# A change to a kernel

A Trainium2 kernel in raw Bass. Each change is traced through the code before it is run; then its result is given, and at the end why.

## The inputs

From the reference program:

~~~python
D_MODEL = 1024
BATCH = 1
SEQ = 256
DEPTH = 1
MIX_WIDTH = D_MODEL
MLSTM_WIDTH = MIX_WIDTH // 2
MLSTM_HEADS = 4
MLSTM_HEAD_DIM = MLSTM_WIDTH // MLSTM_HEADS
MLSTM_CHUNK = 128
MLSTM_M_INIT = -1e30
HYENA_WIDTH = MIX_WIDTH - MLSTM_WIDTH
HYENA_GROUPS = 4
HYENA_GROUP_DIM = HYENA_WIDTH // HYENA_GROUPS
HYENA_ORDER = 2
HYENA_DIRS = 2
HYENA_BANDS = 16
HYENA_EMB_DIM = 1 + 2 * HYENA_BANDS
HYENA_FILTER_HIDDEN = 64
HYENA_WINDOW_SHIFT = 0.05
HYENA_SLOW_DECAY = -math.log(1e-2) / 1.5
HYENA_FAST_DECAY = -math.log(1e-2) / 0.3
SHORT_CONV = 3
N_GATE_COLS = 4 * MLSTM_HEADS
PROJ_COLS = 4 * MLSTM_WIDTH + N_GATE_COLS + (HYENA_ORDER + 1) * HYENA_WIDTH
N_EXPERTS = 16
EC_CAPACITY_FACTOR = 2
EXPERT_FF = 2 * D_MODEL
RMS_EPS = 1e-6
DEPTH_2 = 2
CTX_LEN = 256
GRID_W = 64
HEAD_DIM = 64
NA_HEADS = 6
NA_WIN_ROWS = 8
NA_WIN_COLS = 16
GLA_HEADS = 4
GLA_DK = 32
GLA_DV = 64
GLA_RANK = 16
GLA_GATE_NORM = 16.0
GLA_CHUNK = 64
GQA_Q_HEADS = 6
GQA_KV_HEADS = 2
Q_BLOCK = 128
def setup_inputs(seed=0):
    out = dict(first_inputs(seed))
    for name, value in second_inputs(seed + 1).items():
        if name != "x":
            out[name + "_2"] = value
    return out
def setup_inputs(seed=0):
    import zlib
    import numpy as np
    out = dict(_drawn_inputs(seed))
    spreads = {}
    factors = {'g_mix': 4.938,
     'conv_qk_b': 23.071,
     'mlstm_norm_g': 8.0,
     'hy_freq': 3.54,
     'hyena_norm_g': 5.263,
     'g_ffn': 3.836,
     'g_final': 3.102,
     'ctx_2': 4.089,
     'b_ada_2': 5.517,
     'na_rpb_2': 64.0,
     'gla_wa2_2': 6.03,
     'gla_ba_2': 57.158,
     'gla_norm_w_2': 8.0,
     'gqa_qnorm_w_2': 8.0,
     'gqa_knorm_w_2': 8.0}
    for name, (base, spread) in spreads.items():
        noise = np.random.default_rng([zlib.crc32(name.encode()), seed]).standard_normal(out[name].shape)
        drawn = base * np.exp(spread * noise) if base else spread * noise
        out[name] = jnp.asarray(drawn.astype(out[name].dtype))
    for name, factor in factors.items():
        out[name] = (out[name] * factor).astype(out[name].dtype)
    return out
~~~

## The kernel

This version passes the check below. Parts that the changes do not touch are left out, as marked.

~~~python
from contextlib import ExitStack
import concourse.bass as bass
from concourse import mybir
import numpy as np
ALU = mybir.AluOpType
ACT = mybir.ActivationFunctionType
AX = mybir.AxisListType
F32 = mybir.dt.float32
P = 128
D = 1024
KD = D // P
T = 256
TT = T // P
W = 512
# ... lines 15 to 23 left out
LANES = 8
# ... lines 25 to 123 left out
def build(nc, I, out):
    ctx = ExitStack()
    with ctx:
        def sb(name, shape):
            return ctx.enter_context(nc.sbuf_tensor(name, shape, F32))
        def sem(name):
            return ctx.enter_context(nc.semaphore(name))
# ... lines 131 to 134 left out
        ring = sb("ring", [P, RING])
        par = sb("par", [P, n_cols])
        tab = sb("tab", [P, n_tab])
        XC = sb("XC", [P, KD, 2 * T])
# ... lines 139 to 161 left out
        def KS(o, which, n, k=1):
# ... lines 163 to 180 left out
        T1 = at(23600, 8 * T)
# ... lines 182 to 203 left out
        cpad = at(28324, KD, 32)
# ... lines 205 to 221 left out
        T2 = at(23600, 8 * T)
# ... lines 223 to 272 left out
        w_sum = [[at(9216 + 1024 * i, 4, T) for i in range(3)], [tabs(800, 4, T), tabs(1824, 4, T), XC[:, 0:4, T:2 * T]]]
# ... lines 274 to 285 left out
        def open_bank(pe, name, banks=ALL_BANKS):
            assert name not in place, name
            n = turn_of[banks] = turn_of.get(banks, -1) + 1
            b = banks[n % len(banks)]
            use = uses[b]
            uses[b] += 1
            place[name] = (b, use)
            if use:
                pe.wait_ge(free[b], use)
            return ps[b]
        def close_bank(ins, name):
            ins.then_inc(full[place[name][0]], 1)
        def read_bank(eng, name):
            b, use = place[name]
            eng.wait_ge(full[b], use + 1)
            return ps[b]
# ... lines 302 to 306 left out
            def step(ins, sem=None, frees=None):
                if frees is not None:
                    b, use = place[frees]
                    sem, value = free[b], use + 1
                else:
                    sem = sem or own
                    value = count(sem)
                ins.then_inc(sem, 1)
                eng.wait_ge(sem, value)
            def tell(sem):
                count(sem)
                eng.sem_inc(sem, 1)
# ... lines 319 to 326 left out
        landed = [sem(f"landed{i}") for i in range(LANES)]
# ... lines 328 to 358 left out
        (u_ready, lr_ready, zb_ready, abs_ready, log_ready, sums_ready, gsq_ready, gsqrt_ready,
         groot_ready, nm_ready, pe_ready, pn_ready, pt_ready, res_ready,
         mu_ready, cen_ready, csq_ready, lroot_ready, xhat_ready, sga_ready, hj_ready) = (
# ... lines 362 to 368 stand in the diff
        raw_cols, raw_ready = sem("raw_columns_ready"), sem("raw_operand_ready")
        raw_gate = sem("raw_gate_ready")
        late_used = sem("modulation_rows_added")
# ... lines 372 to 377 left out
        w_ada, w_in, w_out = I["w_ada"][0], I["w_in"][0], I["w_out"][0]
        def ada_slot(w, j):
            return w.rearrange("(k p) n -> p k n", p=P)[:, 2 * (j % 4):2 * (j % 4) + 2, 2048 * (j // 4):2048 * (j // 4) + 2048]
        column = {"q": 0, "k": 512, "v": 1024, "o": 1536, "x1": 2064, "x2": 2576, "z": 3088}
        ada_tiles = [(f"ada{j}", ada_slot(w_ada, j)) for j in range(12)]
        ada_tiles += [(f"ada{l}_{j}", ada_slot(I["w_ada_2"][l], j)) for l in range(2) for j in range((12, 4)[l])]
        stream, at_tile = ada_tiles[:4], 10
        for n, count in (("z", 0), ("x1", 0), ("q", 0), ("x2", 1), ("v", 1), ("o", 3), ("k", 4)):
            stream += [(n, cols(w_in, column[n], 512))] + ada_tiles[at_tile:at_tile + count]
            at_tile += count
        stream += [(f"out{j}", cols(w_out, 512 * j, 512)) for j in range(2)] + ada_tiles[at_tile:]
# ... lines 389 to 398 left out
        def row_before(i):
            return max([j for j in range(i) if row_buffer[j] == row_buffer[i]], default=None)
        n_before = len(stream)
        GROUPS = NE // 4
# ... lines 403 to 417 stand in the diff
            if st == C:
                part = slots[l]
            return lambda *names: [(f"{n}{'xc'[st]}{l}", part[n]) for n in names]
        slots, start = [{}, {}], 0
        for l, name, _, _, w, _, kt in context_blocks():
            slots[l][name] = I["context_weights"][start:start + P * kt * w].rearrange("(p k n) -> p k n", p=P, k=kt)
            start += P * kt * w
        c0, c1 = second(0, C), second(1, C)
        def two_parts(part, stage, name):
            return [(f"{stage}_a", part(name + "a")), (stage, part(name + "b"))]
        def four_parts(part, first, second, name):
            return [(stage, part(name + h)) for stage, h in zip((f"{first}_a", first, f"{second}_a", second), "abcd")]
# ... lines 430 to 439 left out
        CTX_STAGES += [(f"fr{j}", c0(f"fr{j}")) for j in range(11)] + [("mean1", []), ("var1", []), ("gates1", c1("gl_lr"))]
# ... lines 441 to 458 left out
        for s, (kind, i) in enumerate(STEPS):
            if kind == "down":
                g = i // 8
                for a in range(2):
                    stream.append((f"down{g}_{2 * (i % 8) + a}", I["w_down_slots"][2 * g + a, i % 8]))
            else:
                e = i // 2
                w = I["w_" + kind][0, e].rearrange("(h p s) n -> p h s n", p=P, s=2)
                stream += [(f"{kind}{e}_{h}", w[:, h]) for h in (2 * (i % 2), 2 * (i % 2) + 1)]
            if s in CTX_AT:
                stream += CTX_STAGES[CTX_AT[s]][1]
        n_moe = len(stream)
        for l in range(2):
            part = second(l, X)
# ... lines 473 to 481 stand in the diff
                if s in CTX_AT:
                    done.append(next(engine))
                    assert done[-1] == CTX_STAGES[CTX_AT[s]][0], (done[-1], CTX_STAGES[CTX_AT[s]])
            return run
        LEVELS = [256, 128, 64, 32, 16, 8, 4, 2, 1]
# ... lines 487 to 490 left out
        dead = {"ada0_9": 5120, "ada0_10": 0, "ada0_11": 16424}
        early |= {n: dead[name] for n, (name, _) in enumerate(stream) if name in dead}
        in_queries = [name for name, _ in stream].index("ada0_11")
        landing, count = [], [0] * LANES
        place_of, after = [], []
        top = 0
        for n, (name, src) in enumerate(stream):
            count[n % LANES] += 16
            landing.append(count[n % LANES])
            size = int(np.prod(src.shape[1:]))
            if n in early:
                place_of.append((early[n] + RING, early[n] + RING + size))
                after.append(n - LANES)
                continue
            if top + size > RING:
                top = 0
            over = [m for m in range(n) if place_of[m][0] < top + size and top < place_of[m][1]]
            place_of.append((top, top + size))
            after.append(max(over + [n - LANES]))
            top += size
        fi_slot = {(l, j): n for l in range(2) for j in range(11) for n, (name, _) in enumerate(stream) if name == f"fi{j}x{l}"}
# ... lines 512 to 518 stand in the diff
        def slot(n, src):
            b = int(np.prod(src.shape[2:]))
            if n in early:
                return at(early[n], int(np.prod(src.shape[1:])) // b, b)
            return ring[:, slice(*place_of[n])].rearrange("p (a b) -> p a b", b=b)
        freed = []
        ADA = [[("rows", "ada", j)] for j in range(4)] + [[("turn", "ada", 0)], [("sum", "ada", 1)], [("turn", "ada", 1)], [("sum", "ada", 2)]]
        ADA += [[("rows", "ada", 10)], [("rows", "ada", 11)]]
        ADA_GROUPS = [("ada", j) for j in range(3)] + [("ada0_", j) for j in range(3)] + [("ada1_", 0)]
        for g in range(3, 7):
            name, j = ADA_GROUPS[g]
            ADA += [[("rows", name, 4 * j), ("turn", *ADA_GROUPS[g - 1])]] + [[("rows", name, 4 * j + h)] for h in range(1, 4)]
        ADA += [[("turn", "ada1_", 0)]]
        LATE = {n: name for n, (name, _) in enumerate(stream) if name[:4] == "late"}
        late_sum, late_row = at(24064, 2048), at(26112, W)
# ... lines 534 to 536 left out
        def ada_steps(rows, turn, summed):
            at_step = [0]
            def take_steps(count=1):
                for _ in range(count):
                    for kind, name, j in ADA[at_step[0]]:
                        if kind == "rows":
                            rows(name, j)
                        elif kind == "turn":
                            turn(name, j)
# ... lines 546 to 549 left out
        def pe_second(pe, take, release, release_with, skip):
# ... lines 551 to 557 left out
            def project(item, spec, banks, parts=1, st=None, turn=None, kt=KD, between={}):
                held = {}
                for h in range(parts):
                    w = take(item if parts == 1 else item[:-2] + "abcd"[h] + item[-2:])
                    for name, regions in spec:
                        if h == 0:
                            held[name] = open_bank(pe, name, banks)
                        for r, (rows_, region) in enumerate(regions):
                            last = all(r2[1] <= rows_[0] or rows_[1] <= r2[0] for r2, _ in regions[r + 1:])
                            for kk in range(kt // parts):
                                k = h * (kt // parts) + kk
                                if turn is not None and name == spec[0][0] and r == 0:
                                    pe.wait_ge(u_ready[st], KD * turn + k + 1)
# ... lines 571 to 583 left out
            def rank_and_gate(l, N, banks, turn):
                w = take("gl_g" + N)
                b = open_bank(pe, "gl_lr" + N, banks)
                for k in range(KD):
                    pe.wait_ge(u_ready[X], KD * turn + k + 1)
# ... lines 589 to 684 left out
            def level(n, st, run, N, banks):
                m_ = LEVELS[n]
# ... lines 687 to 755 left out
            def context():
# ... lines 757 to 791 left out
                def turn(n):
# ... lines 793 to 876 left out
            def raw_tile(name, w, c, turn, ks=range(KD)):
                b = ps[place[name][0]] if ks[0] else open_bank(pe, name)
                for k in ks:
                    if turn == 0 and k < 4:
                        pe.wait_ge(y_evac, 2 * GROUPS + k + 1)
                    else:
                        pe.wait_ge(raw_ready, KD * turn + k - 3)
# ... lines 884 to 904 left out
            def late_rows(i):
                pe.wait_ge(late_used, SUMMED + 4 * i)
                b = open_bank(pe, f"late_row{i}")
                for g in range(4):
                    m = mm(b[32 * g:32 * g + 32, :], ones[:, 0:32], late_sum[:, W * g:W * g + W], start=True, stop=True)
                close_bank(m, f"late_row{i}")
            def late_turn(i):
                bank, use = place[f"late_row{i}"]
                pe.wait_ge(free[bank], use + 1)
                b = open_bank(pe, f"late_col{i}")
                for x in range(4):
                    m = mm(b[:, 4 * x:4 * x + 4], late_row[:, P * x:P * x + P], ident[:, 0:P:32], start=True, stop=True)
                close_bank(m, f"late_col{i}")
            def latent(l):
# ... lines 919 to 926 stand in the diff
                        level(n, X, 1 + l, N, GLA_BANKS)
# ... lines 928 to 943 left out
                def out_begun(m_):
                    if m_ == 0:
                        pe.wait_ge(o_ready, 2 * l + 2)
                        held["w"] = take("wo0" + N)
                    b = open_bank(pe, f"wo{m_}_{N}", SCORE_BANKS)
                    for k in range(5):
                        mm(b[:, 0:T], held["w"][:, k, P * m_:P * m_ + P], oT[X][:, k, :], start=(k == 0), stop=False)
# ... lines 951 to 971 left out
                def turn(n):
# ... lines 973 to 1051 left out
                def product(o, tokens_, weights, turn=None):
                    for k in range(4):
                        if turn is not None:
                            pe.wait_ge(u_ready[X], KD * (2 * l + 1) + turn + k + 1)
                        m = mm(o, tokens_[:, k, :], weights[:, k, :], start=(k == 0), stop=(k == 3))
                    return m
                def hidden_turned(j):
                    pe.wait_ge(blocks_made, 2 * order(l, j) + 2)
# ... lines 1060 to 1064 left out
                (U11, U12), (U21, U22) = [[U[:, 4 * k:4 * k + 4, P * t:P * t + P] for k in range(2)] for t in range(2)]
                S1, S2, S3, S4 = tok_sum
                for j in range(1, 11):
                    only = j == 1
                    take(f"fi{j}{N}")
                    (B11, T3), (B21, B22) = weight_blocks(l, j)
# ... lines 1071 to 1104 stand in the diff
                    b = open_bank(pe, f"fo{m_}_{N}")
                    if m_ == 0:
# ... lines 1107 to 1112 left out
                            m = mm(b[:, 0:T], w[:, k, 0:P], HID[:, k, :], start=False, stop=(k == 21))
                        close_bank(m, f"fo{m_}_{N}")
# ... lines 1115 to 1122 stand in the diff
                    raw_queries(1, mean)
                else:
# ... lines 1125 to 1130 left out
        def _(pe):
            mm = nc.tensor.matmul
            taken = [0]
            def take(name):
                n = taken[0]
                assert stream[n][0] == name, (stream[n][0], name)
                taken[0] += 1
                pe.wait_ge(landed[n % LANES], landing[n])
                return slot(n, stream[n][1])
            def skip(name):
                assert stream[taken[0]][0] == name
                taken[0] += 1
                freed.append((late_used, SUMMED + 1 + sum(s is late_used for s, _ in freed)))
            def release(ins):
                ins.then_inc(drained, 1)
                freed.append((drained, 1 + sum(s is drained for s, _ in freed)))
            def release_with(name):
                b, use = place[name]
                freed.append((full[b], use + 1))
# ... lines 1150 to 1185 left out
            def ada_sum(name, g):
                pe.wait_ge(late_used, (0, 8, SUMMED)[g])
# ... lines 1188 to 1721 left out
        def dve_mixers(dve, step, tell):
            v = nc.vector
            tt, ts, stt = v.tensor_tensor, v.tensor_scalar, v.scalar_tensor_tensor
# ... lines 1725 to 1743 left out
            for i in range(2):
# ... lines 1745 to 1747 left out
                bb, fr = hhp[0:64, 1 + i:2 + i], hhp[0:64, 0:1]
# ... lines 1749 to 1972 left out
        def dve_moe(dve, step, tell, ada, context):
            v = nc.vector
            tt, ts, stt = v.tensor_tensor, v.tensor_scalar, v.scalar_tensor_tensor
# ... lines 1976 to 2058 left out
        def act_second(act, step, tell):
            a = nc.scalar.activation
            def evac(name, dst, f=ACT.Copy, o=0, n=2 * T, width=P, frees=True, **kw):
                b = read_bank(act, name)
                src = b[0:width, o:o + n]
                if len(dst.shape) == 3:
                    src = src.rearrange("p (a b) -> p a b", a=dst.shape[1])
                step(a(dst, src, f, **kw), frees=name if frees else None)
# ... lines 2067 to 2165 left out
            def raw_operand(turn, m):
                act.wait_ge(res_ready[X], KD * turn + m + 1)
                if m == 0:
                    act.wait_ge(raw_cols, turn + 1)
# ... lines 2170 to 2179 left out
            def context():
# ... lines 2181 to 2291 left out
                keys_turned(1, N)
                yield "na_v1"
# ... lines 2294 to 2299 stand in the diff
                evac("gl_qk" + N, glqk[:, 0, :], n=T, frees=False, scale=32 ** -0.5)
                evac("gl_qk" + N, glqk[:, 1, :], o=T, n=T)
# ... lines 2302 to 2305 left out
                evac("gl_v" + N, glv)
                for n in range(2, 6):
                    level(n, X, 1 + l)
                evac("ga_q0" + N, gaq[:, 0:2, :])
                upper(X, N)
                evac("ga_q1" + N, gaq[:, 2, :], n=T)
# ... lines 2312 to 2350 left out
                def turned_hidden(j):
                    evac(f"fh{j}_{N}", HID[:, 2 * j:2 * j + 2, :])
                    tell(hj_ready[X])
                for j in range(1, 11):
                    b = read_bank(act, f"f1{j}_{N}")
                    step(a(first_copy, b[:, 0:T], ACT.Copy), p1_copied)
                    if j == 1:
                        for i in range(2):
                            act.wait_ge(raw_gate, 2 * l + i + 1)
                            step(a(rawt[:, i, :], rawt[:, i, :], ACT.Silu, bias=cc[:, i:i + 1]))
# ... lines 2361 to 2372 stand in the diff
                    remodulate(X, l, 1)
# ... lines 2374 to 2377 left out
            def first_modulation():
                root_table()
                for m in range(KD):
                    act.wait_ge(res_ready[X], m + 1)
                    step(a(T1[:, T * m:T * m + T], xT[:, m, :], ACT.Square), csq_ready[X])
# ... lines 2383 to 2394 left out
        def dve_second(dve, step, tell):
            v = nc.vector
            tt, ts, stt = v.tensor_tensor, v.tensor_scalar, v.scalar_tensor_tensor
# ... lines 2398 to 2491 left out
            def ahead_of(st, l, r):
# ... lines 2493 to 2497 left out
                step(ts(AB_[st], bias, ALPHA, None, ALU.mult))
            def raw_columns(l, r):
                ahead_of(X, l, r)
                step(tt(GA, A2[X], pc(f"ln{r + 1}_g_{l}", 0, 8), ALU.mult))
                step(ts(raw[:, :, T], GA, -1.0, None, ALU.mult))
                step(v.tensor_copy(raw[:, :, T + 1], B2[X]), raw_cols)
            def raw_value(name, i, scale, shift=None):
# ... lines 2505 to 2508 left out
                else:
                    step(stt(out=t, in0=shift, scalar=b[:, T:T + 1], in1=b[:, 0:T], op0=ALU.mult, op1=ALU.add))
                    step(tt(t, t, scale, ALU.mult))
                return b, t
            def raw_queries(l, scale, shift=None):
                for i in range(3):
                    b, t = raw_value(f"rq{i}x{l}", i, scale, shift)
                    step(ts(naq[:, i, :], t, b[:, T + 1:T + 2], 0.125, ALU.add, ALU.mult), frees=f"rq{i}x{l}")
# ... lines 2517 to 2520 left out
                    tell(raw_gate)
# ... lines 2522 to 2531 stand in the diff
                    if i == 0:
                        dve.wait_ge(sga_ready[X], 11 * l + 1)
                    step(stt(out=HID[:, i, :], in0=t, scalar=b[:, T + 1:T + 2], in1=rawt[:, i, :], op0=ALU.add, op1=ALU.mult),
                         frees=f"rb{i}{N}")
            def centre(st, l, r):
                dve.wait_ge(mu_ready[st], 2 * l + r + 1)
                for m in range(KD):
                    x = ctx_x[st][:, m, :]
                    step(tt(x, x, mu, ALU.subtract), cen_ready[st])
                if st == C:
                    ahead_of(st, l, r)
            def normed(st, l, r):
# ... lines 2544 to 2546 left out
                for m in range(KD):
# ... lines 2548 to 2551 left out
                    step(stt(out=x, in0=x, scalar=pc(f"ln{r + 1}_g_{l}", m), in1=rs2, op0=ALU.mult, op1=ALU.mult), xhat_ready[st])
            def carried(st, l, r):
                n = 2 * l + r
                for m in range(KD):
# ... lines 2556 to 2575 stand in the diff
                        pc("b_ada_1", 16 * i, 16).rearrange("p (g i) -> p g i", i=4), ALU.add), frees=f"late_col{i}")
            def context():
                N = "c0"
                step(ts(A2[C], mod2[:, 0, 8:16, C], 1.0, None, ALU.add))
# ... lines 2580 to 2665 left out
                for j in range(11):
                    if j == 10:
                        for m in range(KD):
                            residual(C, 0, f"fr{m // 2}_{N}", m, T * (m % 2), 40, m % 2 == 1)
                    yield f"fr{j}"
# ... lines 2671 to 2690 left out
            def latent(l):
                N = f"x{l}"
                if l == 0:
# ... lines 2694 to 2699 stand in the diff
                step(tt(qe, qe, bc(glqk[:, 0, :], 1, 2, T), ALU.mult), qe_ready)
                for n in range(3, 8):
# ... lines 2702 to 2719 left out
                for j in range(NU // 4 + 1):
# ... lines 2721 to 2744 left out
                    if j == 4:
                        step(stt(out=og[X], in0=og[X], scalar=pc(f"gla_norm_{l}"), in1=grt, op0=ALU.mult, op1=ALU.mult))
# ... lines 2747 to 2754 left out
                weight_sums(l, 1)
                normed(X, l, 0)
                (U11, U12), (U21, U22) = [[U[:, 4 * k:4 * k + 4, P * t:P * t + P] for k in range(2)] for t in range(2)]
                S1, S2, S3, S4 = tok_sum
                dve.wait_ge(u_ready[X], KD * (2 * l + 1) + 4)
                step(tt(S3, U11, U21, ALU.subtract), sums_made)
                dve.wait_ge(u_ready[X], KD * (2 * l + 1) + 8)
                step(tt(S1, U21, U22, ALU.add), sums_made)
                step(tt(S2, S1, U11, ALU.subtract), sums_made)
                step(tt(S4, U12, S2, ALU.subtract), sums_made)
                raw_gates(N)
                for j in range(1, 11):
                    n = order(l, j)
                    dve.wait_ge(p1_copied, n + 1)
                    b2, b1 = read_bank(dve, f"f2{j}_{N}"), read_bank(dve, f"f1{j}_{N}")
# ... lines 2770 to 2775 stand in the diff
                    step(tt(blocks[:, 1:4:2, :], bc(with_seventh, 1, 2, T), b3[:].rearrange("p (i t) -> p i t", i=2), ALU.add), blocks_made)
                    step(tt(with_sixth, with_sixth, b3[:, T:2 * T], ALU.add), frees=f"f3{j}_{N}")
                    b4 = read_bank(dve, f"f4{j}_{N}")
                    step(tt(blocks[:, 2, :], with_sixth, b4[:, 0:T], ALU.add), frees=f"f4{j}_{N}")
                    dve.wait_ge(sga_ready[X], 11 * l + j + 1)
                    if j > 1:
# ... lines 2782 to 2800 stand in the diff
                    raw_queries(1, rs2, mu)
                    carried(X, l, 1)
# ... lines 2803 to 2817 left out
        def pool_second(pool, step, tell):
            def levels(st, run, N):
                for n in range(8):
# ... lines 2821 to 2824 left out
                        else:
                            pool.wait_ge(lev_used, 7 * run + n - 1 - (n - 2 > 2))
# ... lines 2827 to 2839 stand in the diff
                pool.wait_ge(s_ww, 32 * (l + 1))
                step(nc.gpsimd.tensor_tensor(WW[:, 1:42, :], WW[:, 1:42, :], bc(tb2("neg_col"), 1, 41, 64), ALU.add), ww_ready)
                for n in range(NU):
                    pool.wait_ge(sums_inverted, NU * l + n + 1)
                    step(nc.gpsimd.tensor_scalar(Pr[n % 8], Pr[n % 8], sm[:, n % 8:n % 8 + 1], None, ALU.mult), pn_ready[X])
                for r in range(2):
# ... lines 2846 to 2853 stand in the diff
            context, first_modulation, latent = act_second(act, step, tell)
            act_moe(act, step, tell, act_mixers(act, step, tell), context)
# ... lines 2856 to 2871 left out
        def _(sp):
            for dst, src in ((hw1[0:33, :], I["hy_w1"][0]), (hfe[0:33, :], I["features"]), (hhp[0:64, 0:3], I["hy_cols"])):
                sp.dma_start(dst, src).then_inc(s_hid, 16)
            for dst, src in ((hw2[0:64, :], I["hy_w2"][0]), (w3[0:64, :], I["hy_w3"][0]), (par[:], I["params"])):
                sp.dma_start(dst, src).then_inc(s_fil, 16)
            def load(n):
                name, src = stream[n]
                if after[n] >= 0:
                    sp.wait_ge(*freed[after[n]])
                v = slot(n, src)
                sp.dma_start(v, src).then_inc(landed[n % LANES], 16)
            sp.dma_start(dlt, I["hy_deltas"].to_broadcast([P, 4 * W])).then_inc(s_dlt, 16)
            sp.dma_start(xT, I["xT"].rearrange("(k p) t -> p k t", p=P)).then_inc(s_x, 16)
            load(0)
            sp.dma_start(tab[:], I["tables1"]).then_inc(s_load, 16)
            for n in range(1, 4):
                load(n)
            sp.dma_start(bv, I["b_v"].to_broadcast([P, W])).then_inc(s_row, 16)
            sp.dma_start(bg, I["b_gates"].to_broadcast([P, NG])).then_inc(s_row, 16)
            sp.dma_start(wg, I["w_gates"].rearrange("p (k n) -> p k n", k=KD)).then_inc(s_row, 16)
            sp.dma_start(wr, I["w_router"].rearrange("p (k n) -> p k n", k=KD)).then_inc(s_row, 16)
            def load_row(i):
                if i < 2:
                    read_bank(sp, ("filt111", "kim11")[i])
                if row_before(i) is not None:
                    sp.wait_ge(late_used, row_before(i) + 1)
                sp.dma_start(row_place(i), modulation_row(i)).then_inc(row_landed(i)[0], 16)
            rows_behind = {"x1": range(6), "q": range(6, 10), "x2": range(10, 12)}
            for n in range(4, n_before):
                if stream[n][0] == "ada0_9":
                    sp.wait_ge(y_ready, 2)
                if stream[n][0] == "ada0_10":
                    read_bank(sp, "num111")
                if stream[n][0] == "ada0_11":
                    sp.wait_ge(p_ready, 1)
                load(n)
                for i in rows_behind.get(stream[n][0], ()):
                    load_row(i)
            sp.wait_ge(yh_ready, 2)
            sp.dma_start(XC[:, :, T:2 * T], I["ctxT"].rearrange("(k p) t -> p k t", p=P)).then_inc(s_x, 16)
            for n in range(n_before, len(stream)):
                if n == n_before:
                    sp.wait_ge(h_ready, 2)
                    sp.wait_ge(*freed[in_queries])
                if n == n_before + 6:
                    sp.wait_ge(ht_ready, 4)
                if n == n_before + 12:
                    sp.wait_ge(xs_ready, 8)
                    sp.wait_ge(ct_ready, 2)
# ... lines 2921 to 2927 stand in the diff
                    else:
                        sp.wait_ge(o_ready, 3)
                        bank, use = place["late_col2"]
                        sp.wait_ge(free[bank], use + 1)
                    for half in range(2):
                        src_ = bass.AP(I["rpb"].tensor, (l * 42) * P, [[1, 64], [P, 42 - half], [1, 64]])
                        sp.dma_start(WW[64 * half:64 * half + 64, half:42, :], src_).then_inc(s_ww, 16)
                load(n)
            for j in range(4):
                sp.wait_ge(out_ready, 2 * j + 2)
# ... lines 2938 to 2944 stand in the diff
        x = np.tile(np.asarray(x).reshape(-1), reps)
        return x.reshape(-1, P).T
    i = inputs
    b_in = np.asarray(i["b_in"])[0]
    by_tile = lambda w: np.ascontiguousarray(np.pad(w, ((0, 0), (0, 16))).reshape(KD, P, -1).transpose(1, 0, 2).reshape(P, -1))
    a["w_router"] = by_tile(np.asarray(i["w_router"])[0])
    a["w_gates"] = by_tile(np.asarray(i["w_in"])[0][:, 4 * W:4 * W + NG])
# ... lines 2952 to 2954 left out
    c2 = np.stack([c(i["c_2"]), c(i["c_ctx_2"])], -1).reshape(P, 16)
    parts.append(c2)
    two = {"gla_norm": ("gla_norm_w_2", 2), "qnorm": ("gqa_qnorm_w_2", 2), "knorm": ("gqa_knorm_w_2", 2), "gla_ba": ("gla_ba_2", 1)}
    for l in range(2):
        for n, _ in COLS2:
            src, reps = two.get(n, (n + "_2", 1))
            parts.append(c(np.asarray(i[src])[l], reps))
    a["params"] = np.ascontiguousarray(np.concatenate(parts, 1))
    a["tables1"], a["tables2"], a["tables3"] = tables()
    a["features"] = features()
    a["hy_cols"] = np.ascontiguousarray(np.stack([np.asarray(i[n])[0] for n in ("hy_freq", "hy_b1", "hy_b2")], 1))
    a["b_v"] = np.ascontiguousarray(b_in[None, 1024:1536])
    a["b_gates"] = np.ascontiguousarray(b_in[None, 2048:2064])
    rpb = np.asarray(i["na_rpb_2"])[:, :, 4:11, :].reshape(2, 42, 31)
    a["rpb"] = np.ascontiguousarray(np.pad(rpb, ((0, 0), (0, 0), (48, P - 79))))
    w = np.asarray(i["gla_wa2_2"])
    wa = np.stack([np.pad(w[:, d], ((0, 0), (16 * d, 16 - 16 * d), (0, 0))) for d in range(2)], 1)
    a["gla_wa2"] = np.ascontiguousarray(np.tile(wa.transpose(2, 0, 1, 3), (4, 1, 1, 1)))
    blocks = [np.asarray(i[key])[l].reshape(-1, P, np.asarray(i[key]).shape[2])[k:k + kt, :, c0:c0 + w].transpose(1, 0, 2).reshape(-1)
              for l, _, key, c0, w, k, kt in context_blocks()]
    a["context_weights"] = np.concatenate(blocks)
    w = np.asarray(i["w_down"])[0].reshape(NE // 2, 2, FF // 256, P, 2 * D)
# ... lines 2977 to 2982 stand in the diff
    a["ctxT"] = np.ascontiguousarray(np.asarray(i["ctx_2"])[0].T)
    return a
def kernel(**inputs):
# ... lines 2986 to 2994 left out
    return np.ascontiguousarray(r.results[0]["out"].T)[None]
~~~

## The check

Each version is built for the chip and then run in the instruction-level simulator with its race detector on. The run must end, and the outputs must be finite and agree with the reference within bounds. A version can fail by a data race, a semaphore race, a deadlock, NaN or inf, wrong values, a read of memory that it has not written, or a refusal by the build. The simulator fills memory that was never written with NaN and refuses most reads of bytes that still belong to an earlier tile.

## Change 1, to the kernel above

~~~diff
--- before.py
+++ after.py
@@ -362,7 +362,7 @@
             [sem(n + "_x"), sem(n + "_ctx")] for n in names.split())
         ww_ready, sums_inverted = sem("bias_masked"), sem("softmax_sums_inverted")
         six_ready = sem("six_tiles_summed")
-        sums_made, pool_sums = sem("weight_and_token_sums"), sem("weight_sums_by_pool")
+        sums_made = sem("weight_and_token_sums")
         p1_copied, blocks_made = sem("first_product_copied"), sem("gates_joined_and_hidden_by_token")
         gnorm_ready = sem("gqa_normed_x")
         ab_ready = sem("modulation_ready_ctx")
@@ -403,15 +403,13 @@
         UNITS = 8
         def second(l, st):
             wi, wo = I["w_in_2"][l], I["w_out_2"][l]
-            back = I["w_ffn_out_2"][l].rearrange("(k p) n -> p k n", p=P)
             part = {n: cols(wi, a, w) for n, a, w in
                     (("gl_g", 1664, 288), ("gl_lr", 1920, 32), ("gl_qkv", 1152, 512), ("gl_kv", 1280, 384), ("ga_q", 1952, 384),
                      ("ga_kv", 2336, 256), ("na_q", 0, 384), ("na_k", 384, 384), ("na_v", 768, 384))}
             part |= {"ga_k": cols(wi, 2336, P), "nv": I["w_values_2"][l].rearrange("(k p) n -> p k n", p=P)}
             part |= {f"wo{j}": cols(wo, 512 * j, 512) for j in range(2)}
             part |= {f"fi{j}": I["w_ffn_in_slots"][l, j] for j in range(11)}
-            part |= {f"fo{m}": back[:, :, P * m:P * m + P] for m in range(KD)}
-            part |= {f"fr{j}": back[:, 2 * j:2 * j + 2, :] for j in range(11)}
+            part |= {f"fo{m}": I["w_ffn_out_slots"][l, m] for m in range(KD)}
             part |= {n + "ab"[h]: src[:, 4 * h:4 * h + 4] for n, src in list(part.items()) if n[:2] not in ("fi", "fo", "fr") for h in range(2)}
             part |= {n + "abcd"[h]: cols(wi, a, w)[:, 2 * h:2 * h + 2] for n, a, w in
                      (("gl", 1152, 800), ("ga", 1952, 640), ("na_kv", 384, 768)) for h in range(4)}
@@ -473,9 +471,10 @@
             stream += part("na_q", "gl_g", "gl_qkv", "ga_q", "ga_k", "na_k", "nv", "wo0", "wo1")
             for j in range(11):
                 stream += part(f"fi{j}")
-                if l == 0 and 0 < j < 9:
-                    stream.append((f"late{j - 1}", ada_slot(I["w_ada_2"][1], j + 3)))
-            stream += part(*[f"fo{m}" for m in range(KD)])
+            for m in range(KD):
+                stream += part(f"fo{m}")
+                if l == 0:
+                    stream.append((f"late{m}", ada_slot(I["w_ada_2"][1], m + 4)))
         def stages_of(engine):
             done = []
             def run(s):
@@ -512,7 +511,7 @@
         def order(l, j):
             return 10 * l + j - 1
         def weights_summed(l, j):
-            return 24 * l + (2 if j == 1 else 2 * j + 4)
+            return 44 * l + (4 if j == 1 else 4 * j + 4)
         def weight_blocks(l, j):
             w = slot(fi_slot[l, j], stream[fi_slot[l, j]][1])
             return [[w[:, 4 * k:4 * k + 4, T * f:T * f + T] for f in range(2)] for k in range(2)]
@@ -919,8 +918,12 @@
                 N, bk = f"x{l}", MAIN_BANKS
                 if l == 0:
                     raw_queries(0)
+                if l:
+                    late_rows(2)
                 rank_and_gate(l, N, bk, 2 * l)
                 forget_gates(X, l, N, bk)
+                if l:
+                    late_turn(2)
                 whole(gla(X, l, N, bk))
                 def levels(*ns):
                     for n in ns:
@@ -1071,34 +1074,28 @@
                     T1, T2, T4 = w_sum[j % 2]
                     b = open_bank(pe, f"f1{j}_{N}")
                     product(b[:, 0:T], U11, B11, turn=0 if only else None)
-                    pe.wait_ge(sums_made, weights_summed(l, j) - 1)
+                    b2 = open_bank(pe, f"f2{j}_{N}")
+                    product(b2[:, 0:T], U12, B21, turn=4 if only else None)
+                    pe.wait_ge(sums_made, weights_summed(l, j) - 3)
                     if only:
-                        pe.wait_ge(sums_made, 24 * l + 3)
+                        pe.wait_ge(sums_made, 44 * l + 5)
                     close_bank(product(b[:, T:2 * T], S3, T3), f"f1{j}_{N}")
-                    b = open_bank(pe, f"f2{j}_{N}")
-                    product(b[:, 0:T], U12, B21, turn=4 if only else None)
-                    pe.wait_ge(sums_made, weights_summed(l, j))
+                    pe.wait_ge(sums_made, weights_summed(l, j) - 2)
                     if only:
-                        pe.wait_ge(sums_made, 24 * l + 5)
-                    close_bank(product(b[:, T:2 * T], S2, T2), f"f2{j}_{N}")
+                        pe.wait_ge(sums_made, 44 * l + 7)
+                    close_bank(product(b2[:, T:2 * T], S2, T2), f"f2{j}_{N}")
                     if j > 1:
                         hidden_turned(j - 1)
-                    if l == 0 and j in (6, 10):
-                        late_rows(1 + j // 10)
                     b = open_bank(pe, f"f3{j}_{N}")
-                    pe.wait_ge(pool_sums, 2 * order(l, j) + 1)
+                    pe.wait_ge(sums_made, weights_summed(l, j) - 1)
                     product(b[:, T:2 * T], S1, T1)
-                    pe.wait_ge(pool_sums, 2 * order(l, j) + 2)
+                    pe.wait_ge(sums_made, weights_summed(l, j))
                     close_bank(product(b[:, 0:T], U22, T4), f"f3{j}_{N}")
                     b = open_bank(pe, f"f4{j}_{N}")
                     if only:
-                        pe.wait_ge(sums_made, 24 * l + 6)
+                        pe.wait_ge(sums_made, 44 * l + 8)
                     close_bank(product(b[:, 0:T], S4, B22), f"f4{j}_{N}")
                     release_with(f"f4{j}_{N}")
-                    if l == 0 and j < 9:
-                        skip(f"late{j - 1}")
-                    if l == 0 and j == 7:
-                        late_turn(1)
                 pe.wait_ge(hj_ready[X], 10 * l + 9)
                 for m_ in range(KD):
                     w = take(f"fo{m_}{N}")
@@ -1115,8 +1112,12 @@
                     else:
                         close_bank(tile(b[:, 0:T], w, 0, HID, kt=22), f"fo{m_}_{N}")
                     release_with(f"fo{m_}_{N}")
-                    if l == 0 and m_ == 0:
-                        late_turn(2)
+                    if l == 0:
+                        skip(f"late{m_}")
+                    if l == 0 and m_ == 3:
+                        late_rows(1)
+                    if l == 0 and m_ == 4:
+                        late_turn(1)
                     if m_:
                         mean(1, m_ - 1)
                 if l == 0:
@@ -2294,6 +2295,8 @@
                 yield "state1"
             def latent(l):
                 N = f"x{l}"
+                if l:
+                    evac("late_row2", late_row)
                 gates(X, l, N)
                 forget_gates(X, l, N)
                 gate_logs(X, l)
@@ -2361,12 +2364,12 @@
                         tell(sga_ready[X])
                     else:
                         turned_hidden(j - 1)
-                    if l == 0 and j in (6, 10):
-                        evac(f"late_row{1 + j // 10}", late_row)
                     act.wait_ge(blocks_made, 2 * order(l, j) + 1)
                     step(a(sga[:, j % 2, :].rearrange("p (i t) -> p i t", i=2), blocks[:, 0:2, :], ACT.Silu))
                     tell(sga_ready[X])
                 turned_hidden(10)
+                if l == 0:
+                    evac("late_row1", late_row)
                 centred_squares(X, l, 1, N)
                 norm_root(X, l, 1, N)
                 if l == 0:
@@ -2522,10 +2525,12 @@
             def weight_sums(l, j):
                 n = fi_slot[l, j]
                 (B11, B12), (B21, B22) = weight_blocks(l, j)
-                T2 = w_sum[j % 2][1]
+                T1, T2, T4 = w_sum[j % 2]
                 dve.wait_ge(landed[n % LANES], landing[n])
                 step(tt(B12, B22, B12, ALU.subtract), sums_made)
                 step(tt(T2, B12, B11, ALU.add), sums_made)
+                step(tt(T1, B22, T2, ALU.subtract), sums_made)
+                step(tt(T4, B21, T2, ALU.subtract), sums_made)
             def raw_hidden(l, N):
                 for i in range(2):
                     b, t = raw_value(f"rb{i}{N}", 2 + i, rs2, mu)
@@ -2556,20 +2561,19 @@
                     x = ctx_x[st][:, m, :]
                     dve.wait_ge(u_ready[st], KD * (n + 1) + m + 1)
                     step(ts(x, x, ALPHA, AB_[st][:, m:m + 1], ALU.mult, ALU.add))
-            def late_half(i, k):
+            def late_slot(i):
                 n = next(n for n, name in LATE.items() if name == f"late{i}")
                 w = slot(n, stream[n][1])
-                c = cpad[:, 2 * (i % 4) + k, 0:1]
-                if k == 0:
-                    if i == 4:
-                        read_bank(dve, "late_row1")
-                    dve.wait_ge(landed[n % LANES], landing[n])
-                if i % 4 == 0 and k == 0:
-                    step(ts(late_sum, w[:, k, :], c, None, ALU.mult))
-                else:
-                    step(stt(out=late_sum, in0=w[:, k, :], scalar=c, in1=late_sum, op0=ALU.mult, op1=ALU.add))
-                if k:
-                    tell(late_used)
+                if i == 4:
+                    read_bank(dve, "late_row1")
+                dve.wait_ge(landed[n % LANES], landing[n])
+                for k in range(2):
+                    c = cpad[:, 2 * (i % 4) + k, 0:1]
+                    if i % 4 == 0 and k == 0:
+                        step(ts(late_sum, w[:, k, :], c, None, ALU.mult))
+                    else:
+                        step(stt(out=late_sum, in0=w[:, k, :], scalar=c, in1=late_sum, op0=ALU.mult, op1=ALU.add))
+                tell(late_used)
             def late_columns(i):
                 b = read_bank(dve, f"late_col{i}")
                 step(tt(mod2[:, 1, 16 * i:16 * i + 16, X].rearrange("p (g i) -> p g i", i=4), b[:, 0:16].rearrange("p (i g) -> p g i", g=4),
@@ -2694,6 +2698,8 @@
                     raw_queries(0, rs)
                     enlarge(X)
                 gate_sums(X, l)
+                if l:
+                    late_columns(2)
                 for n in range(3):
                     level(n, X, 1 + l)
                 dve.wait_ge(qe_exp, l + 1)
@@ -2770,6 +2776,8 @@
                     step(tt(with_sixth, first_copy, b2[:, T:2 * T], ALU.add))
                     step(tt(with_seventh, with_sixth, b1[:, T:2 * T], ALU.add), frees=f"f1{j}_{N}")
                     step(tt(blocks[:, 0, :], first_copy, b2[:, 0:T], ALU.add), frees=f"f2{j}_{N}")
+                    if j == 1:
+                        raw_hidden(l, N)
                     if j < 10:
                         weight_sums(l, j + 1)
                     b3 = read_bank(dve, f"f3{j}_{N}")
@@ -2782,19 +2790,15 @@
                         read_bank(dve, f"fh{j - 1}_{N}")
                     step(tt(hid_tok, sga[:, j % 2, :].rearrange("p (i t) -> p i t", i=2), blocks[:, 2:4, :], ALU.mult), blocks_made)
                     if j == 1:
-                        raw_hidden(l, N)
                         carried(X, l, 0)
-                    if l == 0 and 2 <= j < 10:
-                        late_half(j - 2, 0)
-                        late_half(j - 2, 1)
-                    if l == 0 and j == 7:
-                        late_columns(1)
-                if l == 0:
-                    late_columns(2)
                 if l == 0:
                     raw_columns(l, 1)
                 for m in range(KD):
+                    if l == 0:
+                        late_slot(m)
                     residual(X, l, f"fo{m}_{N}", m, 0, 40, True)
+                    if l == 0 and m == 5:
+                        late_columns(1)
                 centre(X, l, 1)
                 normed(X, l, 1)
                 if l == 0:
@@ -2827,13 +2831,6 @@
                     for x in range(2):
                         step(nc.gpsimd.tensor_tensor(hat[st][n % 2][:, x, :], ex[st][n % 2][:, x, :], glqk[:, x, :], ALU.mult),
                              lev_ready if x else None)
-            def weight_sums(l):
-                for j in range(1, 11):
-                    _, (B21, B22) = weight_blocks(l, j)
-                    T1, T2, T4 = w_sum[j % 2]
-                    pool.wait_ge(sums_made, weights_summed(l, j))
-                    step(nc.gpsimd.tensor_tensor(T1, B22, T2, ALU.subtract), pool_sums)
-                    step(nc.gpsimd.tensor_tensor(T4, B21, T2, ALU.subtract), pool_sums)
             levels(C, 0, "c0")
             for l in range(2):
                 levels(X, 1 + l, f"x{l}")
@@ -2846,8 +2843,6 @@
                     for k in range(1, 6):
                         pool.wait_ge(res_ready[X], KD * (2 * l + r + 1) + k + 1)
                         step(nc.gpsimd.tensor_tensor(six, six if k > 1 else xT[:, 0, :], xT[:, k, :], ALU.add), six_ready if k == 5 else None)
-                    if r == 0:
-                        weight_sums(l)
         @block.scalar
         def _(act):
             step, tell = chain(act, act_own)
@@ -2921,7 +2916,7 @@
                     sp.dma_start(arena[:, 0:n_tab2], I["tables2"]).then_inc(s_tab2, 16)
                     sp.dma_start(wa2, I["gla_wa2"]).then_inc(s_tab2, 16)
                     sp.dma_start(tab[:, 2 * P:2 * P + n_tab3], I["tables3"]).then_inc(s_tab2, 16)
-                if stream[n][0] in ("ga_kx0", "na_qx1"):
+                if stream[n][0] in ("ga_kx0", "nvx1"):
                     l = int(stream[n][0][-1])
                     if l == 0:
                         sp.wait_ge(x3_ready, KD)
@@ -2938,7 +2933,7 @@
                 sp.dma_start(out.rearrange("(k p) t -> p k t", p=P)[:, 2 * j:2 * j + 2], xT[:, 2 * j:2 * j + 2]).then_inc(s_out, 16)
             sp.wait_ge(s_out, 64)
 _DIRECT = ["w_ada", "w_in", "w_out", "hy_w1", "hy_w2", "hy_w3", "hy_deltas", "w_gate", "w_up",
-           "w_ada_2", "w_in_2", "w_out_2", "w_ffn_out_2"]
+           "w_ada_2", "w_in_2", "w_out_2"]
 def kernel_arrays(inputs):
     a = {n: np.ascontiguousarray(inputs[n]) for n in _DIRECT}
     def c(x, reps=1):
@@ -2977,6 +2972,8 @@
     a["w_down_slots"] = np.ascontiguousarray(w.transpose(0, 2, 3, 1, 4))
     w = np.asarray(i["w_ffn_in_2"]).reshape(2, KD, P, 2, 11, 256)
     a["w_ffn_in_slots"] = np.ascontiguousarray(w.transpose(0, 4, 2, 1, 3, 5)).reshape(2, 11, P, KD, 512)
+    w = np.asarray(i["w_ffn_out_2"]).reshape(2, 22, P, KD, P)
+    a["w_ffn_out_slots"] = np.ascontiguousarray(w.transpose(0, 3, 2, 1, 4))
     w = np.asarray(i["w_in_2"])
     a["w_values_2"] = np.ascontiguousarray(np.concatenate([w[:, :, 768:1152], w[:, :, 2464:2592]], 2))
     a["xT"] = np.ascontiguousarray(np.asarray(i["x"])[0].T)
~~~

### Trace

1. The hunks, in order:
- Semaphore `pool_sums` removed.
- `back`, `fr{j}` and strided `fo{m}` removed from `second`; `fo{m}` comes from `w_ffn_out_slots[l, m]`.
- Stream: `late0..7` move from behind `fi1..fi8` to behind `fo0..fo7` of layer 0.
- `weights_summed` goes from 24 to 44 per layer.
- PE: `late_rows(2)` and `late_turn(2)` move to `latent(1)`; f1/f2 are interleaved, f3 waits on `sums_made`; `skip`, `late_rows(1)` and `late_turn(1)` move into the fo loop.
- ACT: evacuations of `late_row1` and `late_row2` move.
- DVE: `weight_sums` makes T1 and T4; `late_half` becomes `late_slot`; `late_columns` moves; `raw_hidden` moves ahead of `weight_sums(l, 2)`.
- Pool: `weight_sums` removed.
- SP: the second WW load moves from `na_qx1` to `nvx1`.
- Host: `w_ffn_out_2` leaves `_DIRECT`; the slot array is added.

2. Is the new weight array shaped as the matmul reads it? The host reshapes to (2, 22, P, KD, P) and transposes by (0, 3, 2, 1, 4), giving (2, 8, 128, 22, 128). Index `[l, m]` gives [p, k, n], equal to the old `back[:, :, P*m:P*m+P]`. The read `w[:, k, 0:P]` is unchanged.

3. Does context still find `fr{j}`? `c0 = second(0, C)` replaces `part` by `slots[l]`, filled from `context_blocks()` and `I["context_weights"]`. The host packs those from `i[key]`, the inputs, not from `_DIRECT`. None of the removed entries served the context among the printed uses. The list inside `context_blocks` is left out.

4. Do stream order and `freed` agree? The stream has fi0..fi10, fo0, late0, fo1, late1, ..., fo7, late7. PE per trip does `take(fo m)`, `release_with(fo m)`, `skip(late m)`. That matches at m = 0, 4 and 7. `skip` appends `late_used` values SUMMED+1 to SUMMED+8, and `late_slot` tells once per slot, so late m reaches SUMMED+m+1.

5. Do the sum counts fit? For l = 0, j = 1, T3, T2, T1 and T4 are counts 1 to 4, and `weights_summed` is 4. Token sums S3, S1, S2, S4 are 5, 6, 7, 8, the values waited on (S1 is covered by the wait for 7). For j = 2 the four are 9 to 12, and 4*2+4 = 12. For j = 10 the last is 44. Layer 1 starts at 44. PE waits minus 3 for T3, minus 2 for T2, minus 1 for T1, and the full value for T4. All agree.

6. Can DVE overwrite T1 or T4 while PE reads them? `weight_sums(l, j+1)` writes the parity last used by j-1. DVE has already read f3 and f4 of j-1, so those products are finished. T1 and T4 have two SBUF inputs each, legal on VectorE. The fi slot is freed by `f4{j}`, behind PE's wait for the full sum count, so the DVE reads of B21 and B22 precede the reload.

7. Does opening f2 before closing f1 lock the banks? Openings run f1, f2, fh, f3, f4 per trip. If ALL_BANKS holds 8 banks, f2 of j reuses the bank of f3 of j-2, freed long before. At j = 1 DVE frees earlier raw tiles in `raw_gates` without needing f1. The open order of f1 and f2 is unchanged.

8. Does the moved `raw_hidden` stall? It waits `sga_ready` 11l+1. ACT's j = 1 trip waits for `raw_gate` and tells `sga_ready` before waiting on `blocks_made`, so DVE need not have reached f3. `with_sixth` and `with_seventh` are now live across it. The target `t` of `raw_value` is in left-out lines, so an alias cannot be tested.

9. The late chain in the fo loop. DVE does `late_slot(m)` then residual fo m. At m = 3 late_used reaches SUMMED+4. PE after fo3 runs `late_rows(1)`, which waits for that. DVE's `late_slot(4)` waits for `late_row1`, which is then full. ACT evacuates `late_row1` after `turned_hidden(10)`; PE's `late_turn(1)` after fo4 waits for that; DVE's `late_columns(1)` comes after residual fo5. PE needs nothing from m = 5 to finish `late_turn(1)`, so no cycle shows.

10. Could `mean(1, m)` hold a bank that the loop comes round to? `mean(1, 0)` follows fo1. After it come fo2, fo3, late_row1, fo4, late_col1, fo5, fo6, fo7: eight openings in ALL_BANKS, the eighth landing on the mean's bank if `mean(1, 0)` opened it and it too came from an eight-bank ALL_BANKS rotation. Then fo7 would wait for a bank that is freed only after fo7's residual. The bank set of `mean` is left out, so this stays an open risk.

11. The second half of late. PE in `latent(1)` waits SUMMED+8, reached at `late_slot(7)`. ACT's first latent act is `evac("late_row2", late_row)`; PE's `late_turn(2)` follows `forget_gates`; DVE's `late_columns(2)` follows `gate_sums`. The overwrite of `late_row` follows `late_rows(2)`, which PE issues after `late_turn(1)`. The Trainium skill's TensorE page says matmuls start and complete in program order, so the old row has been read.

12. Are late modulation columns early enough? `late_columns(1)` writes `mod2[:, 1, 16:32]`, used from layer 1's `raw_columns(1, 0)` and first residual on. `late_columns(2)` writes 32:48, used by `raw_columns(1, 0)` and for layer 1's second residual. Both are written earlier on the same DVE stream.

13. `late_sum` is `at(24064, 2048)`, columns 24064 to 26111, now live from the fo loop to `latent(1)`. T1 and T2 are `at(23600, 8 * T)`, 23600 to 25647, an overlap. `first_modulation` writes T1 with squares, but before layer 0's latent. Whether `centred_squares(X, 0, 1)` writes the same region is in left-out lines. If it did, every access would be ordered through `cen_ready` and the squares' own semaphore, and the result would be wrong modulation instead of a race. It is not shown.

14. The WW reload. SP waits at `nvx1` for `o_ready` 3 and the free of `late_col2`. The weights loaded ahead of it include `na_qx1`, `gl_gx1` and `gl_qkvx1`, so PE can reach `late_turn(2)` and DVE can free its bank. Left at `na_qx1`, the wait would have blocked `gl_g`; the move avoids that. Pool waits `s_ww` 64, still reached.

15. Forecast. Counts, stream order and cross-engine waits close on the printed lines. The riskiest access is `late_rows(2)` reading `late_sum` across the norm; its write-to-read order closes on `pe.wait_ge(late_used, SUMMED + 4 * i)`, but its bytes rest on unseen scratch. Next comes the bank of `mean`, a hang if shared. Neither is shown as a fault, so a pass is slightly favoured.

Verdict before the run: it passes the check (chance of passing: 55 in 100).

### Result

The version failed with a data race.

~~~text
RaceCondition: Single-core race (core 0)
WRITE(ring) without proper synchronization with prior op READ(ring) which is PE instruction #5965, but this WRITE is only synchronized with PE instructions through #5962. The current op is SDMA packets on HWDGE queue of SP (qSPDynamicHW) engines 0,1,2,3,4,5,6,7,8,9,10,11,12,13,14,15 (#352 on engine 0).
Prior Instruction I-7276 :  PE Matmult out=[dt.float32@ps6_set:[[512, 128], [1, 256]]] in=[dt.float32@arena_set+18944:[[29100, 128], [1, 256]], dt.float32@ring_set+7168:[[16384, 128], [1, 128]]] start_tensor_calc=False stop_tensor_calc=False tile_size=(128, 128) tile_position=(0, 0) 
Current Instruction I-16131 :  SP DMACopy wait:S[modulation_rows_added]>=19 out=[dt.float32@ring_set+6912:[[16384, 128], [384, 8], [1, 384]]] in=[dt.float32@in_w_in_2_set+2654208:[[2592, 128], [331776, 8], [1, 384]]] queue=qSPDynamicHW mode=Copy oob_is_err=True cce_op=AluOpType.bypass single_packet=False ant_dge_precooked=True  update:S[landed1]+=16
~~~

## Trying a fix

The waiting `SP DMACopy` loads `na_qx1`: offset 2654208 is 1024 * 2592, and its bytes are ring 6912 to 9983. The PE line reads ring+7168. Counting the placements back, `fo6` holds 6912 to 9727 and `late6` 9728 to 13823. Both overlap the load, but `after` keeps only the maximum, `late6`; its `modulation_rows_added` value 19 gives SUMMED as 12. In the moved stream order, DVE runs `late_slot(6)` before `residual` of fo6, so 19 does not show that PE finished fo6. `ga_qx1`, at 0 to 3071, has the same gap with fo7 and late7. The repair must make each late release cover the fo before it. Calling `late_slot(m)` after `residual` supplies that for both loads, through the residual's wait for the product, and leaves ring, stream and counts alone.

~~~diff
--- before.py
+++ after.py
@@ -2795,7 +2795,7 @@
                     raw_columns(l, 1)
                 for m in range(KD):
+                    residual(X, l, f"fo{m}_{N}", m, 0, 40, True)
                     if l == 0:
                         late_slot(m)
-                    residual(X, l, f"fo{m}_{N}", m, 0, 40, True)
                     if l == 0 and m == 5:
                         late_columns(1)
~~~

Value 19 now follows the read of fo6's bank, and 20 that of fo7's, so both loads are ordered behind PE. `late_rows(1)` waits for count 16, which needs only fo3 and its residual, so the swap closes no cycle. All slots are still summed before `centre`. The left-out norm scratch may yet overlap `late_sum`, and the banks of `mean` are unseen; either could be a second fault, but a pass is favoured. Chance of passing: 68 in 100.

The patched version passed the check.

The pass bears out the missing order and cures it: each late release now follows DVE's read of the fo product before it (the body of `residual` is left out). DVE gives up summing a late slot before that residual. The forecast's "needs only fo3 and its residual" is false: count 16 also needs late0 to late3 landed and summed. Its "The repair must make each late release cover the fo before it" is too strict: a further wait by SP on the releases of fo6 and fo7 would also order the two loads it names. `after.append(max(over + [n - LANES]))` still trusts one tile. The patched version was not run on a chip.

## Why change 1 failed

The rule comes from `sp.wait_ge(*freed[after[n]])`: a wait for the newest overlapped tile covers the older ones only where that release, or a wait SP has already made, follows theirs. Before the change, DVE summed late j-2 in trip j, after it had read `f4{j}`, so the release implied that the fi tiles ahead of that slot were consumed.

A chip could be harmed too: the DMA may replace weights that a matmul still reads. The Trainium skill's architecture page says that engines synchronise only through semaphores, and a `late_used` count told ahead of the residual says nothing of the PE matmuls on that fo tile.

The trace in hindsight. Step 4 checked that the `freed` entries exist with the right counts, and closed there. No step visited their consumer, the single newest tile kept in `after`. That a later stream entry is freed later was assumed without checking.

Step 9 stated the deciding fact, "DVE does `late_slot(m)` then residual fo m", but used it only to look for a cycle. Asking there what `late_used` says about PE would have shown that it says nothing of fo m. Which loads span both kinds needs the ring's size and a start address, which only the message prints.

The bank of `mean` in step 10 is untouched in the patched version, and the overlap of `late_sum` with T1 in step 13 remains there; neither was a failure under this check. Step 15's claim that cross-engine waits close was false.

To carry over. When streamed tiles with different releasing engines are reordered in a ring whose loader waits only on the newest overlapped tile, check for each load that this release, or a wait the loader has already made, also implies the release of every older tile overlapped.
